# A change to a kernel

A Trainium2 kernel in raw Bass. Each change is traced through the code before it is run; then its result is given, and at the end why.

## The inputs

From the reference program:

~~~python
D_MODEL = 1024
BATCH = 1
SEQ = 256
DEPTH = 2
N_MIXERS = 2
N_A = (DEPTH + 1) // 2
N_B = DEPTH // 2
LRU_WIDTH = D_MODEL
N_LRU_BLOCKS = 4
LRU_BLOCK = LRU_WIDTH // N_LRU_BLOCKS
CONV_WIDTH = 4
LRU_C = 8.0
A_MIN = 0.9
A_MAX = 0.999
HEAD_DIM = 64
N_HEADS = D_MODEL // HEAD_DIM
Q_BLOCK = 128
D_FF = int(math.ceil(8 * D_MODEL / 3 / 256)) * 256
RMS_EPS = 1e-6
DEPTH_2 = 1
MOBA_HEADS = 8
MOBA_HEAD_DIM = 64
MOBA_WIDTH = MOBA_HEADS * MOBA_HEAD_DIM
MOBA_BLOCK = 256
MOBA_TOPK = 3
MOBA_QCHUNK = 128
HGRN_HEADS = 4
HGRN_KDIM = 128
HGRN_VDIM = 128
HGRN_WIDTH = HGRN_HEADS * HGRN_VDIM
HGRN_CHUNK = 64
LOG_DECAY_MASK = -1e4
EXP_CLIP = 30.0
REL_BUCKETS = 32
REL_MAX_DIST = 2048
PLE_DIM = 256
NEG_INF = -1e30
IN_COLS = (MOBA_WIDTH,) * 4 + (HGRN_HEADS * HGRN_KDIM,) * 2 + (HGRN_WIDTH,) * 2 + (D_MODEL,) * 2
IN_WIDTH = sum(IN_COLS)
_drawn_inputs = setup_inputs
def setup_inputs(seed=0):
    out = dict(first_inputs(seed))
    for name, value in second_inputs(seed + 1).items():
        if name != "x":
            out[name + "_2"] = value
    return out
def setup_inputs(seed=0):
    import zlib
    import numpy as np
    out = dict(_drawn_inputs(seed))
    spreads = {}
    factors = {'lru_gate_b': 8.0,
     'q_norm_gain_2': 8.0,
     'k_norm_gain_2': 8.0,
     'hgrn_out_gain_2': 4.085,
     'rel_bias_2': 5.824}
    for name, (base, spread) in spreads.items():
        noise = np.random.default_rng([zlib.crc32(name.encode()), seed]).standard_normal(out[name].shape)
        drawn = base * np.exp(spread * noise) if base else spread * noise
        out[name] = jnp.asarray(drawn.astype(out[name].dtype))
    for name, factor in factors.items():
        out[name] = (out[name] * factor).astype(out[name].dtype)
    return out
~~~

## The kernel

This version passes the check below. Parts that the changes do not touch are left out, as marked.

~~~python
from contextlib import ExitStack
import concourse.bass as bass
from concourse import mybir
F32 = mybir.dt.float32
F32R = mybir.dt.float32r
U32 = mybir.dt.uint32
ALU = mybir.AluOpType
ACT = mybir.ActivationFunctionType
P = 128
S = 256
D = 1024
DT = D // P
FF = 2816
PAIR = 2 * S
# ... lines 15 to 25 left out
FFN_PAIRS = FF // S
# ... lines 27 to 64 left out
for _layer in range(2):
    for _c in range(2 * FFN_PAIRS):
        PIECES[STAGES[f"ffn_in{_layer}"][0] + _c] = 2
OUT_ORDER = ((0, 0), (1, 0), (0, 1), (1, 1))
IN_ORDER = OUT_ORDER + tuple((q, r) for q in range(2, FFN_PAIRS) for r in range(2))
# ... lines 70 to 87 left out
def build(nc, t, out):
    ctx = ExitStack()
    with ctx:
        def sb(name, shape, dt=F32):
            return ctx.enter_context(nc.sbuf_tensor(name, shape, dt))
        def sem(name):
# ... lines 94 to 126 left out
        ghi = over("ghi", 0, [P, FFN_PAIRS, PAIR], F32R)
        glo = over("glo", 22, [P, FFN_PAIRS, PAIR], F32R)
        gt = over("gt", 44, [P, 2, 2, S])
        sg = over("sg", 48, [P, 2, 2, S])
        blocks = [sq[:, n * PAIR:(n + 1) * PAIR].rearrange("p (b a n) -> p b a n", a=2, n=32) for n in range(2)]
        turned = [xg[:, n, :].rearrange("p (m n) -> p m n", n=S) for n in range(2)]
# ... lines 133 to 155 left out
        mv = over("mv", 30, [P, 2, 512])
        e_odd = over("e_odd", 30, [P, 1024])
        e_even = over("e_even", 34, [P, 1024])
        qe = over("qe", 38, [P, 1024])
        ke = over("ke", 42, [P, 1024])
        turned_keys = ke[:, 2 * PAIR - HGRN_HEADS * P:].rearrange("p (h n) -> p h n", n=P)
        pp_ = over("probs", 34, [P, 4, 384])
        pt = over("probs_t", 40, [P, 4, 384])
        ag = over("ag", 46, [P, 2, PAIR])
        lf = over("log_f", 66, [P, 1024])
        lf_b = over("log_f_b", 70, [P, 1024])
        ones = over("ones", 74, [P, S])
        bg = over("bg", 50, [P, 2, PAIR])
        turned_x = [over(f"turned_x{n}", kb, [P, DT, P], F32R) for n, kb in enumerate((46, 50))]
        square_hi = [over(f"square_hi{n}", kb, [P, 1024], F32R) for n, kb in enumerate((12, 0))]
        square_lo = [over(f"square_lo{n}", kb, [P, 1024], F32R) for n, kb in enumerate((42, 4))]
        mean_r = over("mean_r", 75, [P, P], F32R)
        mean_vr = over("mean_vr", 75.5, [P, P], F32R)
        out_sq_hi = over("out_sq_hi", 12, [P, 1024], F32R)
        out_sq_lo = over("out_sq_lo", 30, [P, 1024], F32R)
        ga = over("ga", 22, [P, 4, PAIR])
        bias = over("bias", 54, [P, 8, S])
        gb = over("gb", 54, [P, 4, PAIR])
        ya = over("ya", 62, [P, 2, PAIR])
        yahi = over("yahi", 66, [P, 4, S], F32R)
        yalo = over("yalo", 70, [P, 4, S], F32R)
        ybhi = over("ybhi", 4, [P, 4, S], F32R)
        yblo = over("yblo", 8, [P, 4, S], F32R)
        mhi = over("mhi", 12, [P, DT, S], F32R)
        mlo = over("mlo", 34, [P, DT, S], F32R)
        ple = over("ple", 42, [P, 2, D])
        bank = [ctx.enter_context(nc.psum_tensor(f"bank{n}", [P, PAIR], F32)) for n in range(8)]
        bias_dram = nc.dram_tensor("bias_scratch", (8, 384), F32, kind="Internal").ap()
        bias_skew = nc.dram_tensor("bias_skew", (P, 8, 384), F32, kind="Internal").ap()
        def cst(name, n=128):
            return const[:, CONST[name]:CONST[name] + n]
        ident = cst("ident")
        hc8, nc8, lbv, omlb = small[:, 0:8], small[:, 8:16], small[:, 16:20], small[:, 20:24]
        sp_a, sp_b = small[:, 24:32], small[:, 32:40]
        lb_a, lb_b = small[:, 40:44], small[:, 44:48]
        eps = small[:, 48:49]
        q_gain = small[:, 49:50]
        last_turned = small[:, 50:51]
        relb = small[0:33, 84:92]
        edge = diag[:, 0, 0:24].rearrange("p (t f) -> p t f", f=DT)
        conv_bias = small[:, 92:100]
        two_gains = small[:, 92:100]
        mx, nmx, sm, rsm = (small[:, 52 + 8 * n:60 + 8 * n] for n in range(4))
        s_x = [sem(f"x_in{n}") for n in range(2)]
        s_ident, s_gain, s_par, s_const, s_p, s_relb = map(
            sem, ("ident_in", "gain_in", "par_in", "const_in", "p_in", "relb_in"))
        raw_full = [[sem(f"raw_full{n}_{half}") for half in range(2)] for n in range(RAWS)]
        hi_done, lo_dve = map(sem, ("hi_done", "lo_dve"))
        chunk_done = sem("chunk_done")
        banks_read = sem("banks_read")
        gain_t, gain_done, par_t, par_done, relb_pad, bkt_t, bkt_done, bkt_out, bias_in, p_t, p_hi, p_lo = map(
            sem, ("gain_t", "gain_done", "par_t", "par_done", "relb_pad", "bkt_t", "bkt_done", "bkt_out", "bias_in", "p_t", "p_hi",
                  "p_lo"))
        xt_mm, x_hi, x_lo, sq_ready, ms_ready, sd_ready, rt_ready, tok_ready, mean_ready, rs_ready, h2_ready = map(
            sem, ("xt_mm", "x_hi", "x_lo", "sq_ready", "ms_ready", "sd_ready", "rt_ready", "tok_ready",
                  "mean_ready", "rs_ready", "h2_ready"))
        bout_in, fgain_in, hg_ready = map(sem, ("bout_in", "fgain_in", "hg_ready"))
        sp_abs, tap_ready, rc_hi, rc_lo, sq_dve = map(
            sem, ("sp_abs", "tap_ready", "rc_hi", "rc_lo", "sq_dve"))
        first_t, first_hi, first_lo = map(sem, ("first_t", "first_hi", "first_lo"))
        w_first = [sem(f"w_first{n}") for n in range(4)]
        bias_rows = sem("bias_rows")
        bias_added = sem("bias_added")
        s_bucket = sem("bucket_in")
        warm_ready = sem("warm_ready")
# ... lines 226 to 233 stand in the diff
        msq, msq_hi, msq_lo, mss, msd, mn_ready, mean_in = map(
            sem, ("msq", "msq_hi", "msq_lo", "mss", "msd", "mn_ready", "mean_in"))
        sc_mm, sc_read, nm_ready, p_exp, p_ready, pt_mm, pt_read, mpv_mm, mpv_read = map(
            sem, ("sc_mm", "sc_read", "nm_ready", "p_exp", "p_ready", "pt_mm", "pt_read",
                  "mpv_mm", "mpv_read"))
        gate_sig, ya_ready, ya_hi, ya_lo = map(sem, ("gate_sig", "ya_ready", "ya_hi", "ya_lo"))
        f_in, f_ready, k_sig, lv_sub, lv_exp, lv_ready, lv_mm, lv_read, lv_zero = map(
            sem, ("f_in", "f_ready", "k_sig", "lv_sub", "lv_exp", "lv_ready", "lv_mm", "lv_read", "lv_zero"))
        yo_mm, yo_sq, yo_sq_lo, yo_mean, yo_sd, yo_read, yb_ready, yb_hi, yb_lo = map(
            sem, ("yo_mm", "yo_sq", "yo_sq_lo", "yo_mean", "yo_sd", "yo_read", "yb_ready", "yb_hi", "yb_lo"))
        mt_mm, m_ready, m_hi, m_lo, pg_mm, pg_sig, fin_ready, y_out = map(
            sem, ("mt_mm", "m_ready", "m_hi", "m_lo", "pg_mm", "pg_sig", "fin_ready", "y_out"))
        dve_own, act_own = sem("dve_own"), sem("act_own")
        w_in = t["lru_w_in"][0].rearrange("(k p) (c n) -> c p k n", p=P, n=S)
        w_gate = [t["lru_gate_w"][0][:, 2 * n:2 * n + 2].rearrange("g n (k p) d -> p g (n k) d", p=P)
                  for n in range(2)]
        w_lru_out = t["lru_w_out"][0].rearrange("(r k p) (c n) -> c r p k n", p=P, k=4, n=WIDE)
        w_ffn_in = t["ffn_w_in"].rearrange("l (r k p) (u q n) -> l q r u p k n", p=P, k=4, u=2, n=S)
        w_ffn_out = t["ffn_w_out"].rearrange("l (k p) (c n) -> l c p k n", p=P, n=WIDE)
        w_qkv = t["attn_w_qkv"][0].rearrange("(k p) (q c n) -> q c p k n", p=P, q=3, n=S)
        w_o = t["attn_w_o"][0].rearrange("(r k p) (c n) -> c r p k n", p=P, k=4, n=WIDE)
        w_mix_wide = t["w_in_2"][0].rearrange("(r k p) (c n) -> c r p k n", p=P, k=4, n=WIDE)
        w_mix = t["w_in_2"][0].rearrange("(k p) (c n) -> c p k n", p=P, n=S)
        w_up = {n: t[n][0].rearrange("(k p) (c n) -> c p k n", p=P, n=512)
                for n in ("w_up_a_2", "w_up_b_2")}
        w_out2 = t["w_out_2"][0].rearrange("(r k p) (c n) -> c r p k n", p=P, k=4, n=WIDE)
        w_ple = t["w_ple_2"][0].rearrange("(k p) n -> p k n", p=P)
        w_pg = t["w_ple_gate_2"][0].rearrange("(r k p) (c n) -> c r p k n", p=P, k=4, n=WIDE)
        block = ctx.enter_context(nc.Block())
        @block.sync
        def _(sp):
            def tiles(c, n):
                return raw[:, c % RAWS, :].rearrange("p (k n) -> p k n", n=n)
            def load(c, dst, src):
                half = dst.shape[1] // 2
                for part in range(2):
                    if c >= RAWS:
                        sp.wait_ge(lo_dve, parts_done(c - RAWS, (part + 1) * parts(c - RAWS) // 2))
                    rows = slice(part * half, (part + 1) * half)
                    sp.dma_start(dst[:, rows], src[:, rows]).then_inc(raw_full[c % RAWS][part], 16)
            def stage(name, src, first=0, end=None):
                c0, n, _ = STAGES[name]
                for c in range(first, n if end is None else end):
                    load(c0 + c, tiles(c0 + c, src(c).shape[-1]), src(c))
            def gates(name, n):
                c = STAGES[name][0]
                for g in range(2):
                    sp.wait_ge(lo_dve, parts_done(c - RAWS, (g + 1) * parts(c - RAWS) // 2))
                    sp.dma_start(raw[:, c % RAWS, g * HALF:(g + 1) * HALF].rearrange("p (k n) -> p k n", n=S),
                                 w_gate[n][:, g]).then_inc(raw_full[c % RAWS][g], 16)
            def ffn(layer):
                c0 = STAGES[f"ffn_in{layer}"][0]
                for c in range(2 * FFN_PAIRS):
                    for part in range(2):
                        sp.wait_ge(lo_dve, parts_done(c0 + c - RAWS, part + 1))
                        rows = slice(2 * part, 2 * part + 2)
                        for u in range(2):
                            sp.dma_start(tiles(c0 + c, WIDE)[:, rows, u * S:(u + 1) * S],
                                         w_ffn_in[(layer, *IN_ORDER[c], u)][:, rows])\
                                .then_inc(raw_full[(c0 + c) % RAWS][part], 16)
                    if layer == 0 and c == 3:
                        sp.dma_start(const[:, P:CONST["bucket"]], t["consts"][:, P:CONST["bucket"]])\
                            .then_inc(s_const, 16)
                    if layer == 0 and 14 <= c < 21:
                        sp.wait_ge(s_const, 16)
                        m, first = LEVELS[c - 13], CONST["levels"] + (c - 13) * P
                        sp.dma_start(const[m:, first + P // 2:first + P], t["consts"][0:P - m, first:first + P // 2])\
                            .then_inc(s_turned, 16)
                    if layer == 0 and 6 <= c < 14:
                        sp.wait_ge(bkt_out, 16)
# ... lines 304 to 306 left out
                for c in range(FFN_PAIRS):
                    for part in range(2):
                        n, k = divmod(4 * c + 2 * part, 2 * FFN_PAIRS)
# ... lines 310 to 313 left out
            for half in range(2):
                cols = slice(half * D // 2, (half + 1) * D // 2)
# ... lines 316 to 319 left out
            rows = (
# ... lines 321 to 331 left out
            for tile, name, src in rows:
# ... lines 333 to 341 left out
            bucket = slice(CONST["bucket"], CONST["bucket"] + 384)
# ... lines 343 to 365 left out
            for j in range(3):
                cols = slice(j // 2 * WIDE, (j // 2 + 1) * WIDE)
                sp.wait_ge(fin_ready, j + 1)
                sp.dma_start(out_v[:, j % 2, cols], h[:, j % 2, cols]).then_inc(y_out, 16)
            for half in range(2):
                cols = slice(WIDE + half * S, WIDE + (half + 1) * S)
# ... lines 372 to 375 left out
        def _(pe):
# ... lines 377 to 449 left out
            def values_wide(c, b, half, turned=False):
                if turned and half == 0:
                    pe.wait_ge(x_turned, 2)
                for k in range(4):
# ... lines 454 to 456 left out
                    for a in range(2):
                        if kk == 0:
                            pe.wait_ge(banks_read, b + a + 1)
                        planes = [x[:, kk, :] for x in turned_x] if a and turned \
# ... lines 461 to 600 left out
            def ffn(layer, ready, count):
# ... lines 602 to 622 left out
                for c in range(FFN_PAIRS):
                    part_ready(c0 + c, 1)
                    for i in range(4):
                        if i == 2:
                            part_ready(c0 + c, 2)
                        n, k = divmod(4 * c + i, 2 * FFN_PAIRS)
                        q = k // 2
                        if n == 0 and k % 2 == 0:
                            pe.wait_ge(g_lo, FFN_PAIRS * layer + q + 1)
                        for a in range(2):
                            cols = slice(k % 2 * S + a * P, k % 2 * S + (a + 1) * P)
                            last = product_wide(bank[ACC_BANKS[n][a]][:, :], (c0 + c) % RING, i,
                                                ghi[:, q, cols], glo[:, q, cols],
                                                k == 0, k == 2 * FFN_PAIRS - 1)
                        if n == 0 and k == 2 * FFN_PAIRS - 1:
                            last.then_inc(acc_mm, 1)
                    last.then_inc(chunk_done, 1)
                    if c == 7:
                        pe.wait_ge(acc_read, 4 * layer + 2)
# ... lines 642 to 683 left out
            def first_two(c0, b0, xn):
                columns_part(c0, b0, xhi, xlo, 0, 4, x_lo, 4 * xn)
                late_transposes(xn, acc_read, 2 * xn)
# ... lines 687 to 710 left out
            def head_squares(kind):
# ... lines 712 to 716 left out
                for n in range(2):
                    cols = slice(n * PAIR, (n + 1) * PAIR)
# ... lines 719 to 752 left out
            def level(j):
# ... lines 754 to 762 left out
                for n in range(HGRN_HEADS):
                    cols = slice(n * P, (n + 1) * P)
# ... lines 765 to 809 left out
            def hgrn_squares():
                pe.wait_ge(mean_in, 2)
                for n in range(2):
                    pe.wait_ge(yo_sq_lo, n + 1)
                    cols = slice(n * PAIR, (n + 1) * PAIR)
# ... lines 815 to 820 left out
            def up_part(c, b, k, hi, lo, rows):
                if k == 0:
                    for a in rows:
                        pe.wait_ge(banks_read, b + a + 1)
                for a in rows:
# ... lines 826 to 847 left out
                last = up_part(c0 + 1, b0 + 2, k, yahi, yalo, (0, 1))
            last.then_inc(chunk_done, 1)
            c0, _, b0 = STAGES["up_b"]
            for k in range(4):
                if k % 2 == 0:
                    part_ready(c0, k // 2 + 1)
                    pe.wait_ge(yb_lo, k // 2 + 1)
                last = up_part(c0, b0, k, ybhi, yblo, (0, 1))
            last.then_inc(chunk_done, 1)
            for k in range(4):
                if k % 2 == 0:
                    part_ready(c0 + 1, k // 2 + 1)
                if k == 3:
                    mixed_transposes(0)
                last = up_part(c0 + 1, b0 + 2, k, ybhi, yblo, (0, 1))
            last.then_inc(chunk_done, 1)
            c0, _, b0 = STAGES["out2"]
            pe.wait_ge(yo_read, 1)
            outputs_wide("out2", mhi, mlo, m_lo, 5, {(1, 2): lambda: mixed_transposes(1)})
            c0p, _, b0p = STAGES["ple"]
            chunk_ready(None, c0p)
            for n in range(2):
                for a in range(2):
                    pe.wait_ge(banks_read, b0p + 2 * n + a + 1)
                    for k in range(2):
                        last = product_wide(bank[(b0p + 2 * n + a) % 4][:, :], c0p % RING, 2 * k + n,
                                            phi[:, k, a * P:(a + 1) * P], plo[:, k, a * P:(a + 1) * P],
                                            k == 0, k == 1)
            last.then_inc(chunk_done, 1)
            late_transposes(5, banks_read, b0 + 4 + 4)
            c0, _, b0 = STAGES["ple_gate"]
            def gate_part(c, a, k0, k1):
                n, r = divmod(c, 2)
                for k in range(k0, k1):
                    kk = 4 * r + k
                    if n == 0 and a == 0 and k % 2 == 0:
                        pe.wait_ge(x_lo, 20 + kk // 2 + 1)
                    last = product_wide(bank[(b0 + 2 * n + a) % 4][:, :], (c0 + c) % RING, k,
                                        xhi[:, kk, a * P:(a + 1) * P], xlo[:, kk, a * P:(a + 1) * P],
                                        kk == 0, kk == DT - 1)
                return last
            def gate_half(c, half):
                dst = bank[4 + half][:, 0:S]
                for k in range(4):
                    kk = 4 * (c - 2) + k
                    xh, xl = xhi[:, kk, P:], xlo[:, kk, P:]
                    wh, wl = (w[:, (c0 + c) % RING, k * WIDE + half * S:k * WIDE + (half + 1) * S] for w in (whi, wlo))
                    nc.tensor.matmul(dst, xh, wh, start=kk == 0, stop=False)
                    nc.tensor.matmul(dst, xh, wl, start=False, stop=False)
                    last = nc.tensor.matmul(dst, xl, wh, start=False, stop=kk == DT - 1)
                return last
            for c in range(4):
                chunk_ready(None, c0 + c)
                for a in range(2):
                    if c % 2 == 0:
                        pe.wait_ge(banks_read, b0 + c + a + 1)
                    if c >= 2 and a == 1:
                        for half in range(2):
                            last = gate_half(c, half)
                            if c == 3 and half == 0:
                                last.then_inc(pg_mm, 1)
                        continue
                    last = gate_part(c, a, 0, 4)
                    if c % 2 and a == 0:
                        last.then_inc(pg_mm, 1)
                last.then_inc(chunk_done, 1)
        @block.gpsimd
        def _(pool):
            for layer in range(2):
                for q in range(FFN_PAIRS):
# ... lines 918 to 924 stand in the diff
                            last = nc.gpsimd.tensor_copy(dst[:, :, :, rows], blocks[q % 2][rows, f::4])
                    last.then_inc(gt_turned, 1)
            pool.wait_ge(x_lo, 20)
            for n, x in enumerate((xhi, xlo)):
                nc.gpsimd.tensor_copy(turned_x[n][:, :, :], x[:, :, S - 1:P - 1:-1]).then_inc(x_turned, 1)
        @block.scalar
        def _(act):
            own = [0]
            def link(ins):
                own[0] += 1
                ins.then_inc(act_own, 1)
                act.wait_ge(act_own, own[0])
            def split_part(c, n):
                width = CHUNK // parts(c)
                part = slice(n * width, (n + 1) * width)
                if c == 0:
                    act.wait_ge(w_first[n], 16)
                else:
                    act.wait_ge(raw_full[c % RAWS][n], landed(c))
                nc.scalar.activation(whi[:, c % RING, part], raw[:, c % RAWS, part], ACT.Copy).then_inc(hi_done, 1)
            def split(c):
                if c >= RING:
                    act.wait_ge(chunk_done, c - RING + 5)
                for n in range(parts(c)):
                    split_part(c, n)
            def ahead(c):
                if c + AHEAD < CHUNKS:
                    split(c + AHEAD)
            def pair(tensor, j):
                return tensor[:, 2 * j:2 * j + 2, :].rearrange("p a n -> p (a n)")
            def x_gain(xn, j, m):
                if xn == 4:
                    return two_gains[:, 2 * j + m:2 * j + m + 1]
                f = COL["mix_norm" if xn % 2 == 0 else "ffn_norm"] + xn // 2 * DT + 2 * j + m
                return par[:, f:f + 1]
            def norm_hi(xn, j):
                if xn == 0 and j == 0:
                    act.wait_ge(first_t, 1)
                elif xn == 0:
                    act.wait_ge(chunk_done, j + 1)
                else:
                    act.wait_ge(xt_mm, 4 * (xn - 1) + j + 1)
                src = [bank[FIRST_BANKS[j][m] if xn == 0 else X_BANKS[j]] for m in range(2)]
                if xn == 5:
                    nc.scalar.activation(pair(xhi, j), src[0][:, :], ACT.Copy).then_inc(x_hi, 1)
                    return
                for m in range(2):
                    if xn == j == 0 and m == 1:
                        act.wait_ge(chunk_done, 1)
                    ins = nc.scalar.activation(xhi[:, 2 * j + m, :], src[m][:, m * S:(m + 1) * S], ACT.Identity,
                                               scale=x_gain(xn, j, m))
                    if xn == j == 0 and m == 0:
                        ins.then_inc(first_hi, 1)
                ins.then_inc(x_hi, 1)
            def norm_square(n, c, src=h, done=None):
                done = 4 * n + 2 * c if done is None else done
                for a in range(2):
                    k = 10 * n + 2 * c + a
                    if done:
                        act.wait_ge(sq_ready, done + a - 1)
                    nc.scalar.activation(sq[:, a * WIDE:(a + 1) * WIDE], src[:, a, c * WIDE:(c + 1) * WIDE], ACT.Square,
                                         accum_out=stat[:, k:k + 1]).then_inc(sq_ready, 1)
            def norm_squares_two(c):
                norm_square(4, c, h, 16 + 4 * c)
                act.wait_ge(hg_ready, 2 * c + 2)
                norm_square(5, c, hg, 18 + 4 * c)
            def norm_root(n):
                act.wait_ge(ms_ready, n + 1)
                nc.scalar.activation(stat[:, 10 * n + 6:10 * n + 8], stat[:, 10 * n + 4:10 * n + 6], ACT.Sqrt,
                                     scale=1.0 / D, bias=eps).then_inc(sd_ready, 1)
# ... lines 995 to 1033 left out
            def rec_hi(j):
                act.wait_ge(banks_read, STAGES["rec"][2] + j + 5)
                nc.scalar.activation(pair(rchi, j), rc[:, j, :], ACT.Copy).then_inc(rc_hi, 1)
            def gate_sigmoids(name, n0):
                for q in range(4):
# ... lines 1039 to 1043 left out
                    for m in range(2):
                        cols = slice(m * S, (m + 1) * S)
# ... lines 1046 to 1049 left out
            def gate_decay(n0):
                act.wait_ge(lru_const, 1)
                act.wait_ge(gate_read, 2 * n0 + 4)
                for f in range(2 * n0, 2 * n0 + 4):
                    cols = slice(f % 2 * S, (f % 2 + 1) * S)
                    nc.scalar.activation(av[:, f // 2, cols], rg[:, f // 2, cols], ACT.Exp,
                                         scale=nc8[:, f:f + 1]).then_inc(a_ready, 1)
                for f in range(2 * n0, 2 * n0 + 4):
                    cols = slice(f % 2 * S, (f % 2 + 1) * S)
# ... lines 1059 to 1066 left out
            def branch_gelu(c, j):
                act.wait_ge(chunk_done, c + 5)
                for m in range(2):
                    cols = slice(m * S, (m + 1) * S)
# ... lines 1071 to 1074 left out
            def y_hi_of(n):
                act.wait_ge(y_ready, n + 1)
                nc.scalar.activation(pair(yhi, n), rc[:, n, :], ACT.Copy).then_inc(y_hi, 1)
# ... lines 1078 to 1080 left out
            split(3)
            nc.scalar.preload_act_table_set("sigmoid_and_others")
            last_tap(1)
            act.wait_ge(bkt_t, 1)
            nc.scalar.activation(bucket_bias[:, :], bank[7][0:8, 0:384], ACT.Copy).then_inc(bkt_done, 1)
            split(4)
            rec_hi(1)
            act.wait_ge(bkt_done, 1)
            act.dma_start(bias_dram, bucket_bias[:, :]).then_inc(bkt_out, 16)
            last_tap(2)
            split(5)
            rec_hi(2)
            last_tap(3)
            split(6)
            gate_sigmoids("gates_a", 0)
            rec_hi(3)
            nc.scalar.preload_act_table_set("exp_and_others")
            gate_decay(0)
            nc.scalar.preload_act_table_set("sigmoid_and_others")
            gate_sigmoids("gates_b", 2)
            gate_decay(2)
            gate_root(0)
            gate_root(2)
            nc.scalar.preload_act_table_set("gelu_apprx_tanh_and_others")
            branch_gelu(STAGES["branch_a"][0], 0)
            c0 = STAGES["branch_b"][0]
            branch_gelu(c0, 1)
            act.wait_ge(chunk_done, 11)
            act.wait_ge(hi_done, parts_done(9, 2))
            split_part(10, 0)
            act.wait_ge(bkt_out, 16)
            y_hi_of(0)
            split_part(10, 1)
            y_hi_of(1)
            split(11)
            branch_gelu(c0 + 1, 2)
            branch_gelu(c0 + 2, 3)
            split(12)
            y_hi_of(2)
            y_hi_of(3)
            act.wait_ge(p_t, 1)
            nc.scalar.activation(phi[:, :, :].rearrange("p a n -> p (a n)"), bank[5][:, :],
                                 ACT.Copy).then_inc(p_hi, 1)
            split(13)
            c0, _, b0 = STAGES["lru_out"]
            def norm_wide(xn, c0, b0):
                ahead(c0 + 3)
                act.wait_ge(banks_read, b0 + 2 + 4)
                norm_square(xn, 0)
                act.wait_ge(banks_read, b0 + 4 + 4)
                norm_square(xn, 1)
                norm_hi(xn, 2)
                norm_hi(xn, 3)
            act.wait_ge(chunk_done, c0 + 2 + AHEAD - RING + 5)
            split_part(c0 + 2 + AHEAD, 0)
            norm_hi(1, 0)
            norm_hi(1, 1)
            split_part(c0 + 2 + AHEAD, 1)
            norm_wide(1, c0, b0)
            def ffn(layer):
                xn = 1 + 2 * layer
                c0, _, b0 = STAGES[f"ffn_in{layer}"]
                def sigmoids(q):
                    act.wait_ge(chunk_done, c0 + unit_end(q) + 5)
                    if q == 0:
                        act.wait_ge(rt_ready, xn + 1)
                    if q >= 2:
                        act.wait_ge(banks_read, b0 + 2 * (q - 2) + 1 + 5)
                    for a in range(2):
# ... lines 1150 to 1156 stand in the diff
                    if p == 1:
                        norm_root(xn)
                    if p == 3:
                        sigmoids(0)
                    if p > 3 and p % 2 == 0:
                        sigmoids(p // 2 - 1)
                    split(c0 + p + AHEAD)
                    if p == 5:
                        gate_hi(0)
                    if p > 5 and p % 2 == 0:
                        gate_hi(p // 2 - 2)
                c0o = STAGES[f"ffn_out{layer}"][0]
                for c in range(FFN_PAIRS):
                    if c == 0:
                        sigmoids(FFN_PAIRS - 1)
                    split(c0o + c + AHEAD)
                    if c == 0:
                        gate_hi(FFN_PAIRS - 2)
                        nc.scalar.preload_act_table_set("sqrt_and_others")
                    if c == 2:
                        gate_hi(FFN_PAIRS - 1)
                    if c == 7:
                        norm_hi(xn + 1, 0)
                        norm_hi(xn + 1, 1)
                        if layer:
                            norm_squares_two(0)
                        else:
                            norm_square(2, 0)
                act.wait_ge(acc_read, 4 * layer + 4)
                if layer:
                    norm_squares_two(1)
                    norm_hi(xn + 1, 2)
                    norm_hi(xn + 1, 3)
                    act.wait_ge(ms_ready, 5)
                    two = stat[:, 40:60].rearrange("p (n x) -> p n x", x=10)
                    nc.scalar.activation(two[:, :, 6:8], two[:, :, 4:6], ACT.Sqrt, scale=1.0 / D)\
                        .then_inc(sd_ready, 1)
                else:
                    norm_square(2, 1)
                    norm_root(2)
                nc.scalar.preload_act_table_set("natural_log_exp_and_others")
                if not layer:
                    norm_hi(xn + 1, 2)
                    norm_hi(xn + 1, 3)
            ffn(0)
            c0, _, b0 = STAGES["qkv"]
            def whole(tensor):
                return tensor[:, :, :].rearrange("p a n -> p (a n)")
            def log_terms(g):
                z = zz[g % 2]
                act.wait_ge(z_read, 4 * g + 4)
                act.wait_ge(arg_ready, 4 * g)
                nc.scalar.activation(whole(pos), whole(z), ACT.Relu).then_inc(pos_ready, 1)
                link(nc.scalar.activation(whole(ee), whole(z), ACT.Abs))
            def log_ends(g):
                link(nc.scalar.activation(whole(ee), whole(ee), ACT.Exp, scale=-1.0))
                for n in range(2):
                    part = ee[:, 2 * n:2 * n + 2, :].rearrange("p a n -> p (a n)")
                    nc.scalar.activation(part, part, ACT.Ln, bias=1.0).then_inc(l_ready, 1)
            def weights(g, *heads):
                if g and heads[0] == 0:
                    act.wait_ge(wt_mm, 4 * g)
                for n in heads:
                    act.wait_ge(arg_ready, 4 * g + n + 1)
                    nc.scalar.activation(ww[:, n, :], zz[g % 2][:, n, :], ACT.Exp).then_inc(w_ready, 1)
            def weight_copies(g):
                if g:
                    act.wait_ge(pv_mm, g)
                for n in range(4):
                    act.wait_ge(wt_mm, 4 * g + n + 1)
                    nc.scalar.activation(wt[:, n, :], bank[4 + n][:, 0:384], ACT.Copy).then_inc(wt_read, 1)
            def outputs(g):
                act.wait_ge(pv_mm, g + 1)
                nc.scalar.activation(ohi[:, g, :], bank[4][:, :], ACT.Copy).then_inc(o_hi, 1)
            for g in range(GROUPS):
                for q in range(3):
# ... lines 1233 to 1243 left out
                    if (g, q) == (0, 1):
                        act.wait_ge(s_const, 16)
                        nc.scalar.activation(mean_r[:, :], cst("mean_head"), ACT.Copy).then_inc(mean_in, 1)
                        nc.scalar.activation(mean_vr[:, :], cst("mean_v"), ACT.Copy).then_inc(mean_in, 1)
# ... lines 1248 to 1274 left out
            def head_square(kind):
# ... lines 1276 to 1279 left out
                nc.scalar.activation(square_hi[kind][:, :], dst[:, :], ACT.Copy).then_inc(msq_hi, 1)
# ... lines 1281 to 1297 left out
            def moba_copies(g):
                for n in range(4):
                    act.wait_ge(pt_mm, 4 * g + n + 1)
                    nc.scalar.activation(pt[:, n, :], bank[4 + n][:, 0:384], ACT.Copy)\
# ... lines 1302 to 1317 left out
            def split_out(n, ready, src, dst, done):
                act.wait_ge(ready, n + 1)
                nc.scalar.activation(dst, src, ACT.Copy).then_inc(done, 1)
# ... lines 1321 to 1365 left out
            for n in range(2):
                cols = slice(n * PAIR, (n + 1) * PAIR)
# ... lines 1368 to 1375 left out
            for n in range(2):
                cols = slice(n * PAIR, (n + 1) * PAIR)
# ... lines 1378 to 1399 left out
            for n in range(2):
                for c in (2 * n, 2 * n + 1):
                    ahead(c0 + c)
                for a in range(2):
# ... lines 1404 to 1409 left out
                    if n and a:
                        for half in range(2):
                            cols = slice(half * S, (half + 1) * S)
# ... lines 1413 to 1422 left out
        def _(dve):
# ... lines 1424 to 1430 left out
            def split_part(c, n):
                width = CHUNK // parts(c)
                part = slice(n * width, (n + 1) * width)
# ... lines 1434 to 1496 left out
            def residual(n, a, src, done):
                cols = slice(n * WIDE, (n + 1) * WIDE)
# ... lines 1499 to 1528 left out
            def square_sum(c):
                cols = slice(c * WIDE, (c + 1) * WIDE)
# ... lines 1531 to 1620 left out
            def split_alone(c, *halves):
                dve.wait_ge(chunk_done, c - RING + 5)
                for n in halves or range(2):
                    part = slice(n * HALF, (n + 1) * HALF)
# ... lines 1625 to 1627 left out
            def scan(n):
                dve.wait_ge(mult_ready, n + 1)
                link(nc.vector.tensor_tensor(rg[:, n, :], rg[:, n, :], ig[:, n, :], ALU.mult))
                for m in range(2):
                    cols = slice(m * S, (m + 1) * S)
# ... lines 1633 to 1641 left out
                                        ALU.subtract).then_inc(y_lo, 1)
            convolve(0)
            split(2)
            conv_lo(0)
            split(3)
            convolve(1)
            split(4)
            conv_lo(1)
            convolve(2)
            split(5)
            conv_lo(2)
            lru_constants()
            convolve(3)
            split(6)
            split_alone(7, 0)
            conv_lo(3)
            split_alone(7, 1)
            gated_input(0)
            gated_input(1)
            decay_factor(0)
            decay_factor(1)
            split_alone(8)
            gated_input(2)
            gated_input(3)
            split_alone(9)
            decay_factor(2)
            decay_factor(3)
            scan(0)
            output(0)
            scan(1)
            output(1)
            split_part(10, 0)
            output_lo(0)
            output_lo(1)
            split_part(10, 1)
            scan(2)
            split_part(11, 0)
            scan(3)
            split_part(11, 1)
            output(2)
            output(3)
            split_part(12, 0)
            output_lo(2)
            output_lo(3)
            split_part(12, 1)
            split(13)
            dve.wait_ge(p_hi, 1)
            nc.vector.tensor_tensor(whole(plo), bank[5][:, :], whole(phi).bitcast(F32),
                                    ALU.subtract).then_inc(p_lo, 1)
            def output_bias(a):
                dve.wait_ge(bout_in, 16)
                nc.vector.tensor_tensor(h[:, a, :], h[:, a, :], whole(xg), ALU.add).then_inc(bias_added, 1)
            output_bias(0)
            c0 = STAGES["lru_out"][0]
            output_bias(1)
            dve.wait_ge(bias_added, 2)
            residual_wide("lru_out", 0)
            split_part(c0 + 2 + AHEAD, 0)
            norm_lo(1, 0)
            norm_lo(1, 1)
            split_part(c0 + 2 + AHEAD, 1)
            norm_end("lru_out", 1)
            def ffn(layer):
                xn = 1 + 2 * layer
                c0, _, b0 = STAGES[f"ffn_in{layer}"]
                def gated(q):
                    for a in range(2):
                        dve.wait_ge(sig_ready, 2 * (FFN_PAIRS * layer + q) + a + 1)
                        nc.vector.scalar_tensor_tensor(
                            out=gt[:, q % 2, a, :], in0=bank[(b0 + 2 * q + a) % 4][:, S:], scalar=tok(xn, a),
                            in1=sg[:, q % 2, a, :], op0=ALU.mult, op1=ALU.mult).then_inc(banks_read, 1)
# ... lines 1713 to 1718 stand in the diff
                def final_gain(c):
                    cols = slice(c * WIDE, (c + 1) * WIDE)
                    for a in range(2):
                        dve.wait_ge(acc_read, 4 * layer + 2 * c + a + 1)
                        nc.vector.tensor_tensor(hg[:, a, cols], h[:, a, cols], fgain[:, cols], ALU.mult)\
                            .then_inc(hg_ready, 1)
                def norm_sum_two():
                    dve.wait_ge(sq_ready, 24)
                    two = stat[:, 40:60].rearrange("p (n x) -> p n x", x=10)
                    link(nc.vector.tensor_tensor(two[:, :, 4:6], two[:, :, 0:2], two[:, :, 2:4], ALU.add))
                    link(nc.vector.tensor_scalar(stat[:, 44:46], stat[:, 44:46], D * EPS, None, ALU.add))
                    nc.vector.scalar_tensor_tensor(out=stat[:, 54:56], in0=stat[:, 44:46], scalar=EPS,
                                                   in1=stat[:, 54:56], op0=ALU.mult, op1=ALU.add)\
                        .then_inc(ms_ready, 1)
                    norm_lo(4, 2)
                    norm_lo(4, 3)
                    dve.wait_ge(sd_ready, 5)
                    nc.vector.reciprocal(two[:, :, 8:10], two[:, :, 6:8]).then_inc(rt_ready, 1)
                    dve.wait_ge(rt_ready, 5)
                    factor_diagonal(5)
                def gate_lo(q):
                    dve.wait_ge(g_hi, FFN_PAIRS * layer + q + 1)
                    nc.vector.tensor_tensor(glo[:, q, :], turned[q % 2].rearrange("p m n -> p (m n)"), ghi[:, q, :].bitcast(F32),
                                            ALU.subtract).then_inc(g_lo, 1)
                for p in range(2 * FFN_PAIRS):
                    if p == 1:
                        norm_factor(xn)
                        if not layer:
                            bound_constants()
                        else:
                            link(nc.vector.tensor_tensor(two_gains, gains("final_norm"), gains("norm_gain"),
                                                         ALU.mult))
                    if p == 3:
                        gated(0)
                    if p > 3 and p % 2 == 0:
                        gated(p // 2 - 1)
                    split(c0 + p + AHEAD)
                    if p == 5:
                        gate_lo(0)
                    if p > 5 and p % 2 == 0:
                        gate_lo(p // 2 - 2)
                c0o = STAGES[f"ffn_out{layer}"][0]
                if layer:
                    dve.wait_ge(fgain_in, 16)
                for c in range(FFN_PAIRS):
                    if c == 0:
                        gated(FFN_PAIRS - 1)
                    split(c0o + c + AHEAD)
                    if c == 0:
                        gate_lo(FFN_PAIRS - 2)
                    if c == 2:
                        gate_lo(FFN_PAIRS - 1)
                    if c == 6:
                        dve.wait_ge(acc_mm, layer + 1)
                        for a in range(2):
                            residual(0, a, bank[ACC_BANKS[0][a]], acc_read)
                        if layer:
                            final_gain(0)
                    if c == 7:
                        norm_lo(xn + 1, 0)
                        norm_lo(xn + 1, 1)
                dve.wait_ge(chunk_done, c0o + 10 + 5)
                for a in range(2):
                    residual(1, a, bank[ACC_BANKS[1][a]], acc_read)
                if layer:
                    final_gain(1)
                    norm_sum_two()
                else:
                    norm_sum(2)
                    norm_factor(2)
# ... lines 1789 to 1960 left out
            def level_factors(j):
# ... lines 1962 to 1970 left out
                else:
# ... lines 1972 to 1974 left out
                    def blocks(x):
                        return x.rearrange("p h (b t) -> p h b t", t=2 * m)
                    both = blocks(ke[:, 0:HGRN_HEADS * P].rearrange("p (h n) -> p h n", n=P))
                    pairs = [(late(qe[:, :]), late(whole(qb)), late(e[:, :]))]
                    for dst, tokens in ((both[:, :, :, 0:m], slice(0, P)), (both[:, :, :, m:], slice(S - 1, P - 1, -1))):
                        rows = slice(0, m) if tokens.step is None else slice(m, 2 * m)
                        pairs.append((dst, *(blocks(heads(x)[:, :, tokens])[:, :, :, rows]
# ... lines 1982 to 2099 left out
            for n in range(2):
                cols = slice(n * PAIR, (n + 1) * PAIR)
# ... lines 2102 to 2104 left out
            for n in range(HGRN_HEADS):
                cols = slice(n * S, (n + 1) * S)
# ... lines 2107 to 2111 left out
            for n in range(2):
                cols = slice(n * PAIR, (n + 1) * PAIR)
# ... lines 2114 to 2124 left out
            for n in range(2):
                cols = slice(n * PAIR, (n + 1) * PAIR)
# ... lines 2127 to 2176 left out
            for n in range(2):
                cols = slice(n * WIDE, (n + 1) * WIDE)
                for a in range(2):
                    if n and a:
                        for half in range(2):
                            part = slice(half * S, (half + 1) * S)
                            cols = slice(WIDE + half * S, WIDE + (half + 1) * S)
# ... lines 2184 to 2239 left out
~~~

## The check

Each version is built for the chip and then run in the instruction-level simulator with its race detector on. The run must end, and the outputs must be finite and agree with the reference within bounds. A version can fail by a data race, a semaphore race, a deadlock, NaN or inf, wrong values, a read of memory that it has not written, or a refusal by the build. The simulator fills memory that was never written with NaN and refuses most reads of bytes that still belong to an earlier tile.

## Change 1, to the kernel above

~~~diff
--- before.py
+++ after.py
@@ -226,8 +226,8 @@
         s_turned, x_turned = map(sem, ("turned_masks_in", "x_turned"))
         lru_const, gate_mm, gate_read, a_ready, mult_ready, y_ready, y_hi, y_lo = map(
             sem, ("lru_const", "gate_mm", "gate_read", "a_ready", "mult_ready", "y_ready", "y_hi", "y_lo"))
-        sig_ready, gt_blocks, gt_turned, g_hi, g_lo, acc_mm, acc_read = map(
-            sem, ("sig_ready", "gt_blocks", "gt_turned", "g_hi", "g_lo", "acc_mm", "acc_read"))
+        sig_ready, gt_blocks, gt_turned, gt_moved, g_hi, g_lo, acc_mm, acc_read = map(
+            sem, ("sig_ready", "gt_blocks", "gt_turned", "gt_moved", "g_hi", "g_lo", "acc_mm", "acc_read"))
         z_mm, z_read, l_ready, pos_ready, past_t, past_ready, wt_mm, wt_read, arg_ready, w_ready, pv_mm, o_hi, o_lo = map(
             sem, ("z_mm", "z_read", "l_ready", "pos_ready", "past_t", "past_ready", "wt_mm", "wt_read", "arg_ready",
                   "w_ready", "pv_mm", "o_hi", "o_lo"))
@@ -918,7 +918,7 @@
                     pool.wait_ge(gt_blocks, FFN_PAIRS * layer + q + 1)
                     if q >= 2:
                         pool.wait_ge(g_lo, FFN_PAIRS * layer + q - 1)
-                    for i in range(4):
+                    for i in range(2):
                         rows = slice(32 * i, 32 * i + 32)
                         for f in range(4):
                             dst = turned[q % 2][32 * f:32 * f + 32].rearrange("p m (a n) -> p m a n", n=P)
@@ -1150,7 +1150,17 @@
                         nc.scalar.activation(sg[:, q % 2, a, :], bank[(b0 + 2 * q + a) % 4][:, 0:S], ACT.Silu,
                                              scale=stat[:, 10 * xn + 8 + a:10 * xn + 9 + a]).then_inc(sig_ready, 1)
                 def gate_hi(q):
+                    act.wait_ge(gt_blocks, FFN_PAIRS * layer + q + 1)
+                    if q >= 2:
+                        act.wait_ge(g_lo, FFN_PAIRS * layer + q - 1)
+                    for i in range(2, 4):
+                        rows = slice(32 * i, 32 * i + 32)
+                        for f in range(4):
+                            dst = turned[q % 2][32 * f:32 * f + 32].rearrange("p m (a n) -> p m a n", n=P)
+                            last = nc.scalar.activation(dst[:, :, :, rows], blocks[q % 2][rows, f::4], ACT.Copy)
+                    last.then_inc(gt_moved, 1)
                     act.wait_ge(gt_turned, FFN_PAIRS * layer + q + 1)
+                    act.wait_ge(gt_moved, FFN_PAIRS * layer + q + 1)
                     nc.scalar.activation(ghi[:, q, :], turned[q % 2].rearrange("p m n -> p (m n)"), ACT.Copy)\
                         .then_inc(g_hi, 1)
                 for p in range(2 * FFN_PAIRS):
@@ -1713,6 +1723,7 @@
                     dve.wait_ge(banks_read, b0 + 2 * q + 1 + 5)
                     if q >= 2:
                         dve.wait_ge(gt_turned, FFN_PAIRS * layer + q - 1)
+                        dve.wait_ge(gt_moved, FFN_PAIRS * layer + q - 1)
                     nc.vector.transpose(blocks[q % 2].rearrange("p b a n -> p a b n"),
                                         gt[:, q % 2].rearrange("p a (b n) -> p a b n", n=32))\
                         .then_inc(gt_blocks, 1)
~~~

### Trace

1. Hunks in order.
   - Semaphores: one name, `gt_moved`, is added between `gt_turned` and `g_hi`, on both sides of the `map`.
   - GpSimd: `range(4)` becomes `range(2)`, so it moves only source partitions 0–63 of `blocks` (in `sq`) into `turned` (in `xg`).
   - ScalarE `gate_hi`: waits on `gt_blocks` and `g_lo`, eight Copy activations for i = 2, 3, an increment of `gt_moved`, and one more wait before the `ghi` copy.
   - VectorE `gated`: one more wait on `gt_moved` before the transpose that rewrites `blocks[q % 2]`.

2. Names. The left side reads sig_ready, gt_blocks, gt_turned, gt_moved, g_hi, g_lo, acc_mm, acc_read, and the string tuple has the same eight in the same order. A shifted binding is excluded. The printed semaphore lists come to about 130 plus two per `RAWS` slot, and there are 256 per core. One more is small growth.

3. Coverage of `turned`. For q = 0, `blocks[0]` is `sq[:, 0:512]` viewed as b = 8, a = 2, n = 32. `blocks[0][rows, f::4]` is therefore [32, 2, 2, 32]. `dst` is [32, 2, 2, 128] and `dst[:, :, :, rows]` is [32, 2, 2, 32], so the shapes match. GpSimd fills columns 0–31 and 32–63 of every 128-column group, for f = 0..3, hence on all four partition quadrants. ScalarE fills 64–95 and 96–127. The union is the whole 128 × 512 tile. No byte has two writers in one trip, so the two engines need no mutual order there. Is any column left unwritten? `range(2)` and `range(2, 4)` together give the former four values of i.

4. Legality on ScalarE. Each operand spans 32 partitions and starts at 0, 32, 64 or 96, with partitions from dim 0 stepping one row. Source and destination quadrants differ, for example source 64–95 to destination 0–31. The Trainium skill's "VectorE" page restricts two SBUF inputs in different quadrants. This instruction has one input, and the eight transfers keep the same partition pairs GpSimd used. The source has three free dimensions (256×2, 32×2, 1×32) and the destination steps are 256, 128 and 1. The "SBUF" page describes an operand as a start address with step/count pairs in a 4-D layout, so three free dimensions fit. `gate_lo` subtracts a bitcast-to-F32 `ghi` from `turned`, without a bitcast on `turned`, which points to F32 data. The declarations of `sq` and `xg` are left out. `ACT.Copy` was already applied to `turned`, and the "ScalarE" page says copy is in every table set, so the `Silu` set is not lost.

5. Read after write on `blocks`. The transpose of trip q does `.then_inc(gt_blocks, 1)`. ScalarE waits for `FFN_PAIRS * layer + q + 1`: 1 at layer 0 q = 0, 6 at q = 5, 11 at q = 10, then 12 through 22 in layer 1. Each value is reached only once that trip's transpose is complete, and the split ScalarE reads follow.

6. Write after read on `blocks`. Can transpose q overwrite the slot while ScalarE still reads trip q − 2? For q = 2 VectorE waits `gt_moved >= 1`, which is raised by the last of the eight copies of trip 0. For q = 10 it waits for 9, raised by trip 8. The increment sits on the eighth copy only. ScalarE's queue is strict FIFO by the "PSUM" page, and the added increment is on an engine instruction rather than a nop. The kernel also uses one increment on the last of two activations in `norm_hi`. Beyond this, `gated(2)` already waits on `sig_ready` from `sigmoids(2)`, which ScalarE issues at p = 6, after `gate_hi(0)` at p = 5.

7. Slots at the layer seam. In layer 1, q = 0 and q = 1 skip the slot wait. Trips 9 and 10 of layer 0 were read by ScalarE before `g_hi` reached 10 and 11, because it waits `gt_moved` 10 and 11 before those copies. VectorE's `gate_lo(9)` and `gate_lo(10)` wait on those `g_hi` values, well before `gated(0)` of layer 1. Layer 1 rewrites of `sq` thus come after the new reads. `norm_square` at c = 7 writes `sq[:, 0:1024]` on ScalarE itself, after its own wait on `gt_moved` 11 at c = 2, so it is ordered too.

8. Writes to `turned`. For q = 2, ScalarE waits `g_lo >= 1`. That is `gate_lo(0)`, which itself waited for `g_hi` 1, so both readers of slot 0 have finished. At q = 10 the value is 9. For q = 0 and 1 in layer 0, `xg` held the bias that `output_bias` reads. VectorE waits `bias_added >= 2` before its later transpose raises `gt_blocks`, so ScalarE's wait covers those reads. For q = 0 and 1 in layer 1, the last printed readers are `gate_hi` and `gate_lo` for 9 and 10. VectorE's later transpose stands behind `sq_ready` and other waits, and `gt_blocks` 12 is the same guard GpSimd has. Use of `xg` in the left-out lines cannot be read; the new writes touch only bytes GpSimd formerly wrote.

9. Read after write on `turned`. The `ghi` copy reads all 512 columns. GpSimd's half is closed by `gt_turned >= q + 1`, since `last` is still bound in the shorter loop. ScalarE's own half is closed by `gt_moved >= q + 1`, so a same-engine stale read is not possible. VectorE reads after `g_hi`, which comes after both.

10. Cycles. ScalarE order: `sigmoids(0)` p = 3, `sigmoids(1)` p = 4, `gate_hi(0)` p = 5, `sigmoids(2)` then `gate_hi(1)` p = 6, `sigmoids(3)` then `gate_hi(2)` p = 8. VectorE order: `gated(0)` p = 3, `gated(1)` p = 4, `gate_lo(0)` p = 5, `gated(2)` then `gate_lo(1)` p = 6. `gate_hi(1)` needs `gt_blocks` 2, from `gated(1)`. `gate_hi(2)` needs `gt_blocks` 3 and `g_lo` 1, both from p ≤ 6. `gated(3)` at p = 8 needs `gt_moved` 2, from p = 6 on ScalarE. At the end, `gated(10)` needs 9 from `gate_hi(8)` at p = 20, and `gate_hi(9)` needs `g_lo` 8 from `gate_lo(7)` at p = 18. Every ScalarE wait added was already implied through GpSimd's same two waits, so no new edge points forward in program order.

11. Semaphore discipline. `gt_moved` has one incrementing engine, steps of one, no clear, and a maximum of 22. A wait for value v is met only by the v-th increment.

12. Weighing. No fault was found. The riskiest new access is ScalarE's write into `xg` columns 64–127 of each group while earlier readers may be active, closed by `act.wait_ge(g_lo, FFN_PAIRS * layer + q - 1)`. Next is VectorE's rewrite of `blocks`, closed by the added `gt_moved` wait. The remaining doubt is the builder's acceptance of the partition-shifting three-dimensional activation. The forecast is a pass.

Verdict before the run: it passes the check (chance of passing: 90 in 100).

### Result

The version passed the check. It also gave the right result on a Trainium2 chip.

## Why change 1 passed

A near version failed with a semaphore race:

~~~text
SemaphoreRace: Activation (I-6470) waits for semaphore $174 gt_turned >= 2, which can be met by Pool (I-5980) (incremented it to 1), Pool (I-5989) (incremented it to 2) and also by Pool (I-5980) (incremented it to 1), Activation (I-6468) (incremented it to 3): on hardware the wait may pass after either.
~~~

From that version to this one:

~~~diff
--- before.py
+++ after.py
@@ -227,6 +227,6 @@
         lru_const, gate_mm, gate_read, a_ready, mult_ready, y_ready, y_hi, y_lo = map(
             sem, ("lru_const", "gate_mm", "gate_read", "a_ready", "mult_ready", "y_ready", "y_hi", "y_lo"))
-        sig_ready, gt_blocks, gt_turned, g_hi, g_lo, acc_mm, acc_read = map(
-            sem, ("sig_ready", "gt_blocks", "gt_turned", "g_hi", "g_lo", "acc_mm", "acc_read"))
+        sig_ready, gt_blocks, gt_turned, gt_moved, g_hi, g_lo, acc_mm, acc_read = map(
+            sem, ("sig_ready", "gt_blocks", "gt_turned", "gt_moved", "g_hi", "g_lo", "acc_mm", "acc_read"))
         z_mm, z_read, l_ready, pos_ready, past_t, past_ready, wt_mm, wt_read, arg_ready, w_ready, pv_mm, o_hi, o_lo = map(
             sem, ("z_mm", "z_read", "l_ready", "pos_ready", "past_t", "past_ready", "wt_mm", "wt_read", "arg_ready",
@@ -1159,6 +1159,7 @@
                             dst = turned[q % 2][32 * f:32 * f + 32].rearrange("p m (a n) -> p m a n", n=P)
                             last = nc.scalar.activation(dst[:, :, :, rows], blocks[q % 2][rows, f::4], ACT.Copy)
-                    last.then_inc(gt_turned, 1)
-                    act.wait_ge(gt_turned, 2 * (FFN_PAIRS * layer + q + 1))
+                    last.then_inc(gt_moved, 1)
+                    act.wait_ge(gt_turned, FFN_PAIRS * layer + q + 1)
+                    act.wait_ge(gt_moved, FFN_PAIRS * layer + q + 1)
                     nc.scalar.activation(ghi[:, q, :], turned[q % 2].rearrange("p m n -> p (m n)"), ACT.Copy)\
                         .then_inc(g_hi, 1)
@@ -1722,5 +1723,6 @@
                     dve.wait_ge(banks_read, b0 + 2 * q + 1 + 5)
                     if q >= 2:
-                        dve.wait_ge(gt_turned, 2 * (FFN_PAIRS * layer + q - 1))
+                        dve.wait_ge(gt_turned, FFN_PAIRS * layer + q - 1)
+                        dve.wait_ge(gt_moved, FFN_PAIRS * layer + q - 1)
                     nc.vector.transpose(blocks[q % 2].rearrange("p b a n -> p a b n"),
                                         gt[:, q % 2].rearrange("p a (b n) -> p a b n", n=32))\
~~~

The easiest place to break is `gate_hi`: the `ghi` copy reads all of `turned[q % 2]`, half written by Pool and half by ScalarE's own eight copies. The passing version keeps one counter per producer. `gt_turned` is raised only by Pool, `gt_moved` only by ScalarE, and the copy waits for `q + 1` of each (layer 0), so each value has one possible sequence of increments.

The near version raised `gt_turned` from both engines and waited for `2 * (FFN_PAIRS * layer + q + 1)`. At q = 0 that is 2, meant as one Pool plus one ScalarE increment. Pool's trip 1 skips the `g_lo` wait (`if q >= 2`) and needs only `gt_blocks` 2, so Pool can supply both. The message says this: Pool I-5980 to 1, Pool I-5989 to 2, or I-5980 with Activation I-6468. The wait of I-6470 could then pass before the last ScalarE copy completed. The Trainium skill's "VectorE" page reports stale same-engine reads without a semaphore, one ScalarE case among them, so stale data in `ghi` is likely on a chip; not run.

The rule that a wait must not be satisfiable by different increments comes from the message. In VectorE's slot guard, `gt_moved >= q - 1` (layer 0) likewise protects ScalarE's reads of `blocks`. The passing version also gave the right result on a chip.

The trace in hindsight. The forecast was right. Step 11 decided it: "one incrementing engine" for `gt_moved`, with steps 6 and 9 supplying its two uses. Step 10 is false where it says "Every ScalarE wait added was already implied through GpSimd's same two waits": `gt_moved >= q + 1` (layer 0) depends on ScalarE's own eight copies, which are issued just before it, so it closes no cycle. Step 4's "Source and destination quadrants differ" holds for six of the eight copies: for i = 2, f = 2 and i = 3, f = 3 the quadrant is the same, which does not touch the verdict. These numbers recount correctly: 22 increments, value 9 at q = 10, p = 20 for `gate_hi(8)`. Step 7's `sq[:, 0:1024]` takes `WIDE` from a left-out line, and step 8's layer 1 ordering rests partly on left-out lines. The result settles the doubt about the partition-shifting activation being accepted.

To carry over. When work guarded by one semaphore is split over two engines, check whether one engine can run a trip ahead and supply the increments meant for the other; a wait on a summed count is safe only if no other mix of increments reaches it.
